# A change to a kernel

A Trainium2 kernel in raw Bass. Each change is traced through the code before it is run; then its result is given, and at the end why.

## The inputs

From the reference program:

~~~python
D_MODEL = 1024
BATCH = 1
SEQ = 256
DEPTH = 1
HEAD_DIM = 64
N_HEADS_MOBA = 8
N_HEADS_SB = 8
D_MOBA = N_HEADS_MOBA * HEAD_DIM
D_SB = N_HEADS_SB * HEAD_DIM
MOBA_BLOCK = 256
MOBA_TOP_K = 3
Q_CHUNK = 128
ROPE_THETA = 500000.0
ROPE_DIM = HEAD_DIM // 4
D_FF = 2816
FFN_RES = 0.5
EPS = 1e-6
D_IN = 3 * D_MOBA + 3 * D_SB + 2 * D_MODEL
NEG = -1e30
DEPTH_2 = 2
CHUNK = 64
N_MEM = 256
A_GROUPS = 4
A_GROUP_DIM = 128
A_WIDTH = A_GROUPS * A_GROUP_DIM
A_BLOCK = 128
FOX_HEADS = 8
FOX_HEAD_DIM = 64
FOX_WIDTH = FOX_HEADS * FOX_HEAD_DIM
Q_BLOCK = 128
POOL_WINDOWS = (2, 4, 8, 16)
POOL_GROUP_DIM = 128
POOL_WIDTH = len(POOL_WINDOWS) * POOL_GROUP_DIM
CONV_WIDTH = 512
CONV_K = 3
MIX_WIDTH = 1024
EVEN_IN = 2 * A_WIDTH + 3 * FOX_WIDTH + FOX_HEADS
ODD_IN = POOL_WIDTH + 3 * CONV_WIDTH
XA_HEADS = 4
XA_HEAD_DIM = 128
XA_WIDTH = XA_HEADS * XA_HEAD_DIM
D_FF_2 = -(-(8 * D_MODEL) // (3 * 256)) * 256
N_EVEN = (DEPTH_2 + 1) // 2
N_ODD = DEPTH_2 // 2
def setup_inputs(seed=0):
    out = dict(first_inputs(seed))
    for name, value in second_inputs(seed + 1).items():
        if name != "x":
            out[name + "_2"] = value
    return out
def setup_inputs(seed=0):
    import zlib
    import numpy as np
    out = dict(_drawn_inputs(seed))
    spreads = {}
    factors = {'b_gate': 8.0,
     'g_xa_2': 8.0,
     'g_mem_2': 5.558,
     'xa_gq_2': 8.0,
     'xa_gk_2': 8.0,
     'e_g_qn_2': 5.912,
     'e_g_kn_2': 5.207,
     'o_s_pool_2': 2.95}
    for name, (base, spread) in spreads.items():
        noise = np.random.default_rng([zlib.crc32(name.encode()), seed]).standard_normal(out[name].shape)
        drawn = base * np.exp(spread * noise) if base else spread * noise
        out[name] = __import__('jax').numpy.asarray(drawn.astype(out[name].dtype))
    for name, factor in factors.items():
        out[name] = (out[name] * factor).astype(out[name].dtype)
    return out
~~~

## The kernel

This version passes the check below. Parts that the changes do not touch are left out, as marked.

~~~python
from contextlib import ExitStack
import numpy as np
import concourse.bass as bass
from concourse import mybir
from concourse.alu_op_type import AluOpType as ALU
# ... lines 6 to 11 stand in the diff
T = 256
NT = T // P
D = 1024
KT = D // P
FF = 2816
FC = 256
NFC = FF // FC
NEG = -1e30
EPS = 1e-6
ROPE_HALF = 8
POOL_WINDOWS = (2, 4, 8, 16)
UNIT = 1024
NRAW = 3
NSPLIT = 6
WARM_UP = (8, 2)
LEAD = 4
STREAM = [("ffn0", 66), ("w_in", 40), ("branch_sb", 4), ("branch_moba", 4), ("w_out", 8),
          ("ffn1", 66), ("mem_k0", 4), ("mem_v0", 4), ("e_in", 20), ("mem_k1", 4), ("mem_v1", 4), ("e_out", 8),
          ("xq0", 4), ("xo0", 4), ("ffn2", 66), ("o_in", 16), ("o_out", 8), ("xq1", 4), ("xo1", 4), ("ffn3", 66)]
FIRST = {}
TOTAL = 0
# ... lines 33 to 86 left out
def two_block_kernel(nc, d, out):
    ctx = ExitStack()
    with ctx:
        def sb(name, shape, dt=F32):
            return ctx.enter_context(nc.sbuf_tensor("sb_" + name, shape, dt))
        def sem(name):
            return ctx.enter_context(nc.semaphore(name))
# ... lines 94 to 97 left out
        aTh = sb("aTh", [P, KT, T], F32R)
        aTl = sb("aTl", [P, KT, T], F32R)
        yTh = sb("yTh", [P, KT, T], F32R)
        yTl = sb("yTl", [P, KT, T], F32R)
        hTh = sb("hTh", [P, 2, T], F32R)
        hTl = sb("hTl", [P, 2, T], F32R)
# ... lines 104 to 109 left out
        scores = sb("scores", [P, 2, 384])
        probs = sb("probs", [P, 4, 512])
        probsT = sb("probsT", [P, 2, 512])
# ... lines 113 to 121 left out
        ws_raw = probs[:, 0, :].rearrange("p (g s) -> p g s", g=4)
# ... lines 123 to 139 left out
        logf = sb("logf", [P, NT, 8])
        logt = sb("logt", [P, NT, 8])
        pos_i = sb("pos_i", [P, NT], I32)
        pos_f = sb("pos_f", [P, NT])
        invf = sb("invf", [P, ROPE_HALF])
        ang = sb("ang", [P, NT, ROPE_HALF])
        turn = sb("turn", [P, NT, ROPE_HALF])
        turn_h = sb("turn_h", [P, NT, ROPE_HALF], F32R)
        turn_l = sb("turn_l", [P, NT, ROPE_HALF])
        turn_p = sb("turn_p", [P, NT, ROPE_HALF])
        sin_t = sb("sin_t", [P, NT, ROPE_HALF])
        cos_t = sb("cos_t", [P, NT, ROPE_HALF])
        zf = z[:, :, :, :].rearrange("p t m c -> p (t m c)")
        gf = gates[:, :, :].rearrange("p t c -> p (t c)")
        final_gain = zf[:, 0:D]
        gvB = z[:, 1, 5, :]
        mem_x = gf[:, 0:NT * D].rearrange("p (t c) -> p t c", t=NT)
        kTm = [gf[:, D * l:D * l + D].rearrange("p (h t) -> p h t", h=4) for l in range(2)]
        memT = gf[:, NT * D:].rearrange("p (k t) -> p k t", k=KT)
        band = gf[:, NT * D:NT * D + 4 * 384].rearrange("p (g t) -> p g t", g=4)
# ... lines 160 to 165 stand in the diff
        rope = shared[:, 1536:2048].rearrange("p (j h c) -> p j h c", j=4, h=16)
        aug = shared[:, :].rearrange("p (m t h c) -> p m t h c", m=2, t=NT, h=8)
        kz = [probs[:, 0:2, :], shared[:, 0:1024].rearrange("p (t c) -> p t c", t=NT)]
        vm = [vm0[:, :, :], shared[:, 1024:2048].rearrange("p (t c) -> p t c", t=NT)]
        qkf = qkT[:, :, :, :].rearrange("p m h t -> p (m h t)")
        augT = qkf[:, :].rearrange("p (m h t) -> p m h t", m=2, h=8)
        qTx = qkT[:, 0, :, :]
        poolT = qkT[:, 0, :, :]
        convT = qkT[:, 1, :, :]
        xgT = qkf[:, 2 * 1024:2 * 1024 + 4 * 258].rearrange("p (b t) -> p b t", b=4)
        bank = [ctx.enter_context(nc.psum_tensor(f"bank{i}", [P, 512], F32)) for i in range(8)]
        def kview(ap):
            return ap.rearrange("(k p) n -> p k n", p=P)
        ffn_w = [tuple(kview(d[n][l]) for n in names) for names, l in (
            (("ffn1_w_gate", "ffn1_w_up", "ffn1_w_down"), 0),
            (("ffn2_w_gate", "ffn2_w_up", "ffn2_w_down"), 0),
            (("w_gate_2", "w_up_2", "w_down_2"), 0),
            (("w_gate_2", "w_up_2", "w_down_2"), 1))]
        ffn_alpha = [0.5, 0.5, 1.0, 1.0]
        FFN_NORM = [0, 2, 5, 8]
# ... lines 186 to 189 left out
                     6: (7, COL["g_mix_2"] + 8), 7: (8, COL["g_xa_2"] + 8), 8: (9, COL["g_ffn_2"] + 8)}
        MEM1_FILL = 4
        AFTER_OUT = (2, 4, 5, 7, 8)
        loaded = [sem(f"loaded{i}") for i in range(NRAW)]
        high_done = sem("high_done")
        low_done = sem("low_done")
        units_used = sem("units_used")
        x_loaded = [sem(f"x_loaded{i}") for i in range(3)]
        first_loaded = sem("first_loaded")
        first_high = sem("first_high")
        first_low = sem("first_low")
        x_ready = sem("x_ready")
        x_pre = sem("x_pre")
        xt_psum = sem("xt_psum")
        a_high = sem("a_high")
        a_low = sem("a_low")
        ssq_done = sem("ssq_done")
        rstd_ready = sem("rstd_ready")
        silu_done = sem("silu_done")
        h_ready = sem("h_ready")
# ... lines 210 to 215 stand in the diff
        rows_set = sem("rows_set")
        gain_in = sem("gain_in")
        vecs_psum = sem("vecs_psum")
        m0_high = sem("m0_high")
        m0_low = sem("m0_low")
        km_psum = sem("km_psum")
        km_evac = [sem("km_evac_a"), sem("km_evac_d")]
        sb_gated = sem("sb_gated")
        vecs_ready = sem("vecs_ready")
        const_set = sem("const_set")
        pos_in = sem("pos_in")
        ang_ready = sem("ang_ready")
        cos_arg = sem("cos_arg")
        rope_tab = sem("rope_tab")
        rope_done = sem("rope_done")
        bias_in = sem("bias_in")
        small_in = sem("small_in")
        ws_in = sem("ws_in")
        ws_psum = sem("ws_psum")
        ws_copied = sem("ws_copied")
# ... lines 236 to 323 left out
        def head_cols(h):
            return slice(64 * h, 64 * h + 64)
        xv = d["x"][0].rearrange("(t p) c -> p t c", p=P)
        block = ctx.enter_context(nc.Block())
        @block.sync
        def _(sp):
            def free_raw(u, c=0):
                if u >= NRAW:
                    sp.wait_ge(low_done, u - NRAW + 1 + 6 * c)
            def load_square(u, w, k0, n0):
                free_raw(u)
                for j in range(2):
                    sp.dma_start(raw[:, u % NRAW, 512 * j:512 * j + 512],
                                 w[:, k0 + j, n0:n0 + 512]).then_inc(loaded[u % NRAW], 16)
            def load_chunk(u, w, n0, kts=KT):
                for i in range(kts // 2):
                    load_square(u + i, w, 2 * i, n0)
            def load_quarters(u, w):
                for i, (kq, h) in enumerate(QUARTERS):
                    free_raw(u + i)
                    for j in range(2):
# ... lines 345 to 354 stand in the diff
                free_raw(u, c)
                for j in range(2):
                    sp.dma_start(raw[:, u % NRAW, 512 * j:512 * j + 512],
                                 ffn_w[f][2][:, bass.ds(k, 1), 512 * j:512 * j + 512])\
                      .then_inc(loaded[u % NRAW], 16)
            def load_ffn(f):
                u = FIRST[f"ffn{f}"]
                for i in range(4):
                    if f == 0 and i == 0:
                        load_first_unit()
                    else:
# ... lines 366 to 378 stand in the diff
                        sp.dma_start(raw[:, 0, 512 * k + FC * g:512 * k + FC * g + FC], ffn_w[0][g][:, k, 0:FC])\
                          .then_inc(first_loaded if k == 0 else loaded[0], 16)
            sp.dma_start(x[:, :, 0:T], xv[:, :, 0:T]).then_inc(x_loaded[0], 16)
            load_ffn(0)
            w_in, w_sb, w_mo = kview(d["w_in"][0]), kview(d["w_branch_sb"][0]), kview(d["w_branch_moba"][0])
            w_o = kview(d["w_out"][0])
            for m, n0 in enumerate(W_IN_COLS):
                load_chunk(FIRST["w_in"] + 4 * m, w_in, n0)
            for n in range(2):
                load_chunk(FIRST["branch_sb"] + 2 * n, w_sb, 512 * n, 4)
            for i, (n, g) in enumerate(OUT_MOBA):
                load_square(FIRST["branch_moba"] + i, w_mo, 2 * g, 512 * n)
            for i, (n, g) in enumerate(OUT_8):
                load_square(FIRST["w_out"] + i, w_o, 2 * g, 512 * n)
            load_ffn(1)
            e_in, e_out = kview(d["e_w_in_2"][0]), kview(d["e_w_out_2"][0])
            wkv = [kview(d["xa_wkv_2"][l]) for l in range(2)]
            wq = [kview(d["xa_wq_2"][l]) for l in range(2)]
            wo = [kview(d["xa_wo_2"][l]) for l in range(2)]
            load_chunk(FIRST["mem_k0"], wkv[0], 0)
# ... lines 399 to 419 left out
            for n in range(2):
                for t in range(NT):
                    sp.wait_ge(x_ready, 32 + 2 * n + t + 1)
                    sp.dma_start(ov[:, t, 512 * n:512 * n + 512], x[:, t, 512 * n:512 * n + 512])\
                      .then_inc(stored, 16)
            sp.wait_ge(stored, 64)
        @block.gpsimd
        def _(pool):
# ... lines 428 to 476 left out
            for _ in range(2):
                link(pool.tensor_scalar(turn[:], ang[:], float(1.0 / (2.0 * np.pi)), MAGIC, ALU.mult, ALU.add))
                link(pool.tensor_scalar(turn[:], turn[:], MAGIC, None, ALU.subtract))
                link(pool.tensor_copy(turn_h[:], turn[:]))
                link(pool.tensor_tensor(turn_l[:], turn[:], turn_h[:].bitcast(F32), ALU.subtract))
                for part in two_pi_parts():
                    for n_part in (turn_h[:].bitcast(F32), turn_l[:]):
                        link(pool.tensor_scalar(turn_p[:], n_part, part, None, ALU.mult))
                        link(pool.tensor_tensor(ang[:], ang[:], turn_p[:], ALU.subtract))
# ... lines 486 to 522 left out
        def _(act):
# ... lines 524 to 528 left out
            def copy(dst, src, scale=1.0):
                return act.activation(dst, src, ACT.Copy, scale=scale)
            def split(u, c=0):
                u = u + LEAD
                if isinstance(c, int):
                    u, c = u + 6 * c, 0
                    if u >= TOTAL:
                        return
                act.wait_ge(loaded[u % NRAW], 32 * (u // NRAW + 1) + 64 * c)
                if u >= NSPLIT:
                    act.wait_ge(units_used, u - NSPLIT + 1 + 6 * c)
                copy(wh[:, u % NSPLIT, :], raw[:, u % NRAW, :]).then_inc(high_done, 1)
# ... lines 541 to 543 left out
            def xt_high_pair(norm, g):
                col = NORM_FILL[norm][1]
                act.wait_ge(xt_psum, 4 * norm + g + 1)
                for j in range(2):
                    copy(aTh[:, 2 * g + j, :], bank[6 + g % 2][:, T * j:T * j + T],
                         vecs[:, col + 2 * g + j:col + 2 * g + j + 1]).then_inc(a_high, 1)
            def xt_high(norm, half):
                for g in (2 * half, 2 * half + 1):
                    xt_high_pair(norm, g)
            squares = [0]
            def junk_free():
                if squares[0]:
                    act.wait_ge(ssq_done, squares[0])
            def token_ssq(stat, src):
                for t in range(NT):
                    junk_free()
                    squares[0] += 1
                    act.activation(junk[:], src[:, t, :], ACT.Square,
                                   accum_out=ssq[:, 2 * stat + t:2 * stat + t + 1]).then_inc(ssq_done, 1)
            def rs(stat, t):
                return rstd[:, 2 * stat + t:2 * stat + t + 1]
            def rstd_known(stat):
                act.wait_ge(rstd_ready, RSTD_ORDER[stat] + 1)
            def load_tables(number):
                act.add_instruction(mybir.InstLoadActFuncSet(name=nc.get_next_instruction_name(), act_func_set_id=number))
            def ffn(f, tail=None):
                u, norm = FIRST[f"ffn{f}"], FFN_NORM[f]
                def silu_step(c, first_bank=0):
# ... lines 572 to 588 stand in the diff
                        split(u - 1)
                    xt_high(norm, 1)
                split(u)
                token_ssq(norm, x)
                load_tables(SILU_SET)
                split(u + 1)
                rstd_known(norm)
# ... lines 596 to 605 stand in the diff
            act.dma_start(ident[:], d["c_ident"]).then_inc(ident_in, 16)
            act.dma_start(gain_rows, d["ffn1_norm"][0].rearrange("(k p) -> k p", p=P)).then_inc(gain_in, 16)
            act.dma_start(x[:, :, T:512], xv[:, :, T:512]).then_inc(x_loaded[1], 16)
            load_tables(SILU_SET)
            act.wait_ge(vecs_psum, 1)
            copy(vecs[:, 0:KT], bank[2][:, 0:KT]).then_inc(vecs_ready, 1)
            act.wait_ge(vecs_ready, 1)
            xt_high_pair(0, 0)
            act.wait_ge(first_loaded, 32)
            copy(wh[:, 0, 0:512], raw[:, 0, 0:512]).then_inc(first_high, 1)
            act.wait_ge(loaded[0], 32)
            copy(wh[:, 0, 512:UNIT], raw[:, 0, 512:UNIT]).then_inc(high_done, 1)
            xt_high_pair(0, 1)
            splits(1 - LEAD, 2)
            xt_high(0, 1)
            split(3 - LEAD)
            def rest_of_vecs():
                act.wait_ge(vecs_psum, 2)
                copy(vecs[:, KT:NCOL], bank[7][:, KT:NCOL]).then_inc(vecs_ready, 1)
                act.wait_ge(vecs_ready, 2)
            ffn(0, rest_of_vecs)
# ... lines 627 to 637 left out
            copy(wsT[:, :, :], bank[4][:, :]).then_inc(ws_copied, 1)
            splits(u0 + 1, 3)
            rstd_known(1)
            def qt_evac(at, k, scale):
                act.wait_ge(at.qt_psum, 2 * k + 1)
                copy(qkT[:, k, 0:2, :], bank[6][:, :], scale).then_inc(at.qt_evac_a, 1)
            for m in range(6):
# ... lines 645 to 659 left out
                copy(z[:, 0, m, :], bank[W_IN_BANKS[m]][:, :], rs(1, 0)).then_inc(mix_evac_a, 1)
            def scores_step(at, heads, i):
                kind, _ = heads[i]
                act.wait_ge(at.s_read, i + 1)
                if kind == "sb":
                    s = soft[:, i % 2, :]
                    link(act.activation(s, scores[:, i % 2, :], ACT.Abs))
# ... lines 667 to 671 left out
                for t, (a, b) in enumerate(((0, P), (P, 3 * P))):
                    ins = act.activation(probs[:, i % 4, a:b], scores[:, i % 2, a:b], ACT.Exp,
                                         bias=rneg[:, i % 2, t:t + 1], accum_out=rsum[:, i % 2, t:t + 1])
                ins.then_inc(at.sm_exp, 1)
            def stick_step(at, heads, i):
# ... lines 677 to 681 left out
                act.activation(probs[:, i % 4, 0:384], scores[:, i % 2, :], ACT.Exp).then_inc(at.sb_probs, 1)
            def pt_step(at, i, width, src=bank[6]):
# ... lines 684 to 686 left out
                copy(probsT[:, i % 2, 0:width], src[:, 0:width]).then_inc(at.pt_evac, 1)
            def y_step(at, i, kt0):
# ... lines 689 to 692 left out
                copy(yTh[:, kt0 + j, :], bank[7][:, T * (j % 2):T * (j % 2) + T]).then_inc(at.y_high, 1)
# ... lines 694 to 715 left out
            def merged_high(half):
                for g in (2 * half, 2 * half + 1):
                    act.wait_ge(mgt_psum, g + 1)
                    copy(yTh[:, 2 * g:2 * g + 2, :], bank[MERGED_BANKS[g]][:, :]).then_inc(mgt_high, 1)
# ... lines 720 to 723 left out
            def memory_high():
                for g in (0, 2):
                    act.wait_ge(mt_psum, g + 1)
                    copy(memT[:, 2 * g:2 * g + 2, :], bank[MEM_BANKS[g]][:, :]).then_inc(mt_evac[0], 1)
                for k in range(KT):
                    act.wait_ge(mt_evac[k // 2 % 2], k // 4 + 1)
                    col = COL["g_mem_2"] + k
                    copy(yTh[:, k, :], memT[:, k, :], vecs[:, col:col + 1]).then_inc(m0_high, 1)
# ... lines 732 to 736 left out
            def evac(n_units, bank_, stat, dst, done, func=ACT.Copy, tiles=(0,)):
                act.wait_ge(units_used, n_units)
                for t in tiles:
                    ins = act.activation(dst[:, t, :], bank[bank_ + t][:, :], func, scale=rs(stat, t))
                ins.then_inc(done, 1)
            head_squares_n = [0]
            def head_squares(src, done, dst=junk[:]):
                for sem_, n in done:
                    act.wait_ge(sem_, n)
# ... lines 746 to 749 left out
                act.activation(dst.rearrange("p (t c) -> p t c", t=NT), src, ACT.Square).then_inc(sq_done, 1)
            def km_high(l):
                act.wait_ge(km_psum, 2 * l + 1)
                copy(kTm[l][:, 0:2, :], bank[6][:, :], vecs[:, COL["xa_gk_2"] + l:COL["xa_gk_2"] + l + 1])\
# ... lines 754 to 758 left out
            copy(wf_hl[:, :, 0:8], wf[:, :, :]).then_inc(wf_high, 1)
# ... lines 760 to 788 left out
            def aug_evac(m, g, gain):
                act.wait_ge(fox_at.qt_psum, 4 * m + g + 1)
                copy(augT[0:66, m, 2 * g:2 * g + 2, :], bank[6][0:66, :], vecs[0:66, gain:gain + 1])\
# ... lines 792 to 803 left out
            def memory_high_1(i):
                act.wait_ge(units_used, u0 + 17 + i)
                for k in (2 * i, 2 * i + 1):
                    col = COL["g_mem_2"] + KT + k
                    copy(aTh[:, k, :], memT[:, k, :], vecs[:, col:col + 1]).then_inc(a_high, 1)
# ... lines 809 to 814 left out
            for g in range(2):
                act.wait_ge(ya_psum, g + 1)
                copy(yTh[:, 2 * g:2 * g + 2, :], bank[6 + g][:, :]).then_inc(ya_high, 1)
# ... lines 818 to 828 left out
            def cross(l):
# ... lines 830 to 836 left out
                for h in range(2):
                    act.wait_ge(units_used, u + 3 + h)
                    c = slice(256 * h, 256 * h + 256)
                    copy(z[:, 0, 0, c], bank[4 - 4 * h][:, 0:256], rs(norm, 0)).then_inc(even_evac_a, 1)
                    head_squares(z[:, :, 0, c], ((even_evac_a, 6 + 2 * l + h), (even_evac_d, 4 + 2 * l + h)), junk[:, 0:512])
                    act.wait_ge(at.qt_psum, 2 * l + h + 1)
                    copy(qTx[:, 2 * h:2 * h + 2, :], bank[6 + h][:, :], vecs[:, COL["xa_gq_2"] + l:COL["xa_gq_2"] + l + 1])\
                        .then_inc(at.qt_evac_a, 1)
                for i in range(7):
# ... lines 846 to 849 left out
                    if i < 4:
                        act.wait_ge(at.s_read, 4 * l + i + 1)
                        for t in range(NT):
                            ins = act.activation(probs[:, i, T * t:T * t + T], bank[2 + i][:, T * t:T * t + T],
# ... lines 854 to 857 left out
                    if 3 <= i:
                        act.wait_ge(at.pv_psum, 4 * l + i - 2)
                        copy(yTh[:, i - 3, :], bank[XA_Y_BANKS[(i - 3) % 2]][:, 0:T]).then_inc(at.y_high, 1)
# ... lines 861 to 873 left out
            copy(poolT[:, 0:2, :], bank[4][:, :]).then_inc(pool_evac[0], 1)
            splits(u0 + 6, 2)
            for g in range(4):
                act.wait_ge(yc_psum, g // 2 + 1)
                copy(yTh[:, g, :], bank[6 + g // 2][:, T * (g % 2):T * (g % 2) + T],
# ... lines 879 to 884 left out
            copy(xgT[:, 0:2, 2:258], bank[4][:, :]).then_inc(xgt_evac[0], 1)
# ... lines 886 to 888 left out
            for g in range(2):
                act.wait_ge(yd_ready, g + 1)
                copy(yTh[:, 4 + 2 * g:6 + 2 * g, :], convT[:, 2 * g:2 * g + 2, :]).then_inc(yd_high, 1)
# ... lines 892 to 895 left out
        def _(dve):
# ... lines 897 to 903 left out
            def split(u, c=0):
                u = u + LEAD
                if isinstance(c, int):
                    u, c = u + 6 * c, 0
                    if u >= TOTAL:
                        return
                dve.wait_ge(high_done, u + 1 + 6 * c)
                dve.tensor_tensor(wl[:, u % NSPLIT, :], raw[:, u % NRAW, :],
                                  wh[:, u % NSPLIT, :].bitcast(F32), ALU.subtract).then_inc(low_done, 1)
# ... lines 913 to 915 left out
            def xt_low_pair(norm, g):
                fill, col = NORM_FILL[norm]
                dve.wait_ge(a_high, 8 * fill + 2 * g + 2)
                for j in range(2):
                    k = 2 * g + j
                    dve.scalar_tensor_tensor(aTl[:, k, :], bank[6 + g % 2][:, T * j:T * j + T],
                                             vecs[:, col + k:col + k + 1], aTh[:, k, :].bitcast(F32),
                                             ALU.mult, ALU.subtract).then_inc(a_low, 1)
# ... lines 924 to 926 left out
            def hand_over(alpha, banks, ready, done, norm, last_units):
# ... lines 928 to 932 left out
                for half in range(2):
                    if half == 0 and ready[0] == ready[1]:
                        sem_, n = ready[0]
                        dve.wait_ge(sem_, n)
# ... lines 937 to 939 left out
                    else:
                        for t in range(NT):
                            sem_, n = ready[2 * half + t]
                            dve.wait_ge(sem_, n)
                            update(half, t, 0, 512).then_inc(done, 1)
                    if left:
                        split(left.pop(0))
                    if norm is not None:
                        xt_low(norm, half)
                for u in left:
                    split(u)
            def hand_over_units(first, n_first, n_second, banks, norm, n_left=1):
                a, b = (units_used, FIRST[first] + n_first), (units_used, FIRST[first] + n_second)
                hand_over(1.0, banks, [a, a, b, b], x_ready, norm,
                          range(FIRST[first] + n_second - n_left, FIRST[first] + n_second))
            def ffn(f, done, norm_after, tail=None):
                u, norm = FIRST[f"ffn{f}"], FFN_NORM[f]
                def mul_step(c, first_bank=0):
                    for t in range(NT):
                        dve.wait_ge(silu_done, 2 * NFC * f + t + 1 + 2 * c)
                        dve.scalar_tensor_tensor(hid[:, t, :], bank[first_bank + t][:, FC:2 * FC], rs(norm, t),
                                                 silu[:, t, :], ALU.mult, ALU.mult).then_inc(h_ready, 1)
# ... lines 962 to 981 stand in the diff
                hand_over(ffn_alpha[f], [2, 4], [(acc_done, 3 * f + 1), (acc_done, 3 * f + 2), (acc_done, 3 * f + 3),
                                                 (units_used, u + 66)], done, norm_after, [u + 65])
            dve.wait_ge(vecs_ready, 1)
            xt_low_pair(0, 0)
            dve.wait_ge(first_high, 1)
            dve.tensor_tensor(wl[:, 0, 0:512], raw[:, 0, 0:512], wh[:, 0, 0:512].bitcast(F32), ALU.subtract)\
               .then_inc(first_low, 1)
            dve.wait_ge(high_done, 1)
            dve.tensor_tensor(wl[:, 0, 512:UNIT], raw[:, 0, 512:UNIT], wh[:, 0, 512:UNIT].bitcast(F32), ALU.subtract)\
               .then_inc(low_done, 1)
            xt_low_pair(0, 1)
            splits(1 - LEAD, 2)
            xt_low(0, 1)
            split(3 - LEAD)
            def rest_of_vecs():
                dve.wait_ge(vecs_ready, 2)
                col = COL["e_g_qn_2"]
                link(dve.tensor_scalar(vecs[0:64, col:col + 1], vecs[0:64, col:col + 1], 0.125, None, ALU.mult))
            ffn(0, x_ready, 1, rest_of_vecs)
            u0 = FIRST["w_in"]
            dve.wait_ge(rstd_ready, RSTD_ORDER[1] + 1)
            dve.wait_ge(consts_in, 48)
            def evac(n_units, bank_, stat, dst, done):
                dve.wait_ge(units_used, n_units)
                dve.tensor_scalar(dst[:, 1, :], bank[bank_ + 1][:, :], rs(stat, 1), None, ALU.mult).then_inc(done, 1)
# ... lines 1007 to 1010 left out
            def rotate():
# ... lines 1012 to 1014 left out
                for t in range(NT):
# ... lines 1016 to 1023 left out
                    dve.tensor_tensor(x1, rope[:, 0], rope[:, 1], ALU.subtract)
# ... lines 1025 to 1044 left out
            def scores_step(at, heads, i):
# ... lines 1046 to 1055 left out
                s = scores[:, i % 2, :]
# ... lines 1057 to 1063 left out
            def weights_step(at, heads, i):
                kind, _ = heads[i]
                n_sb = sum(k == "sb" for k, _ in heads)
                if kind == "sb":
                    s, q = scores[:, i % 2, :], sp_sum
# ... lines 1069 to 1074 left out
                    dve.tensor_tensor(s, s, csum[:, :], ALU.subtract).then_inc(at.arg_done, 1)
# ... lines 1076 to 1078 left out
                for t, (a, b) in enumerate(((0, P), (P, 384))):
                    ins = dve.tensor_scalar(probs[:, i % 4, a:b], probs[:, i % 4, a:b], rinv[:, i % 2, t:t + 1], None, ALU.mult)
                ins.then_inc(at.sm_probs, 1)
            def y_step(at, i, kt0):
# ... lines 1083 to 1086 left out
                dve.tensor_tensor(yTl[:, kt0 + j, :], bank[7][:, T * (j % 2):T * (j % 2) + T],
                                  yTh[:, kt0 + j, :].bitcast(F32), ALU.subtract).then_inc(at.y_low, 1)
# ... lines 1089 to 1128 left out
            def merged_low(half):
                for g in (2 * half, 2 * half + 1):
                    dve.wait_ge(mgt_high, g + 1)
                    dve.tensor_tensor(yTl[:, 2 * g:2 * g + 2, :], bank[MERGED_BANKS[g]][:, :],
                                      yTh[:, 2 * g:2 * g + 2, :].bitcast(F32), ALU.subtract).then_inc(mgt_low, 1)
# ... lines 1134 to 1142 left out
            def memory_low():
# ... lines 1144 to 1147 left out
                for k in range(KT):
                    dve.wait_ge(m0_high, k + 1)
                    col = COL["g_mem_2"] + k
                    dve.scalar_tensor_tensor(yTl[:, k, :], memT[:, k, :], vecs[:, col:col + 1],
                                             yTh[:, k, :].bitcast(F32), ALU.mult, ALU.subtract).then_inc(m0_low, 1)
# ... lines 1153 to 1168 left out
            def head_scale(n, slot, heads, src, dst):
# ... lines 1170 to 1173 left out
                for t in range(NT):
                    ins = dve.tensor_tensor(dst[:, t], s[:, t], r[:, t, :].unsqueeze(2).broadcast_to([P, heads, w]), ALU.mult)
# ... lines 1176 to 1184 left out
            dve.tensor_tensor(wf_hl[:, :, 8:16], wf[:, :, :], wf_hl[:, :, 0:8].bitcast(F32), ALU.subtract).then_inc(wf_low, 1)
# ... lines 1186 to 1213 left out
            dve.scalar_tensor_tensor(logf[:, :, :], logf[:, :, :], 0.0, logt[:, :, :], ALU.min, ALU.subtract).then_inc(f_ready, 1)
# ... lines 1215 to 1243 left out
            def memory_low_1(i):
                for k in (2 * i, 2 * i + 1):
                    col = COL["g_mem_2"] + KT + k
                    dve.wait_ge(a_high, 8 * MEM1_FILL + k + 1)
                    dve.scalar_tensor_tensor(aTl[:, k, :], memT[:, k, :], vecs[:, col:col + 1],
                                             aTh[:, k, :].bitcast(F32), ALU.mult, ALU.subtract).then_inc(a_low, 1)
# ... lines 1250 to 1266 left out
            for g in range(2):
                dve.wait_ge(ya_high, g + 1)
                dve.tensor_tensor(yTl[:, 2 * g:2 * g + 2, :], bank[6 + g][:, :], yTh[:, 2 * g:2 * g + 2, :].bitcast(F32),
                                  ALU.subtract).then_inc(ya_low, 1)
# ... lines 1271 to 1286 left out
            def cross(l):
# ... lines 1288 to 1299 left out
                for i in range(7):
# ... lines 1301 to 1310 left out
                    if 1 <= i < 5:
# ... lines 1312 to 1314 left out
                        for t in range(NT):
                            p = probs[:, j, T * t:T * t + T]
# ... lines 1317 to 1320 left out
                    for j in {4: (0, 1), 5: (2,), 6: (3,)}.get(i, ()):
                        dve.wait_ge(at.y_high, 4 * l + j + 1)
                        dve.tensor_tensor(yTl[:, j, :], bank[XA_Y_BANKS[j % 2]][:, 0:T], yTh[:, j, :].bitcast(F32),
                                          ALU.subtract).then_inc(at.y_low, 1)
# ... lines 1325 to 1338 left out
            for g in range(4):
                dve.wait_ge(yc_high, 2 * (g // 2) + 2)
                dve.scalar_tensor_tensor(yTl[:, g, :], bank[6 + g // 2][:, T * (g % 2):T * (g % 2) + T],
                                         vecs[:, COL["o_s_pool_2"] + g:COL["o_s_pool_2"] + g + 1],
                                         yTh[:, g, :].bitcast(F32), ALU.mult, ALU.subtract).then_inc(yc_low, 1)
# ... lines 1344 to 1369 left out
            for g in range(2):
                dve.wait_ge(yd_high, g + 1)
                dve.tensor_tensor(yTl[:, 4 + 2 * g:6 + 2 * g, :], convT[:, 2 * g:2 * g + 2, :],
                                  yTh[:, 4 + 2 * g:6 + 2 * g, :].bitcast(F32), ALU.subtract).then_inc(yd_low, 1)
# ... lines 1374 to 1378 left out
        def _(pe):
            def tok(t):
                return slice(P * t, P * t + P)
            def products(dst, lh, ll, w_hi, w_lo, start, stop):
                pe.matmul(dst, lh, w_hi, start=start, stop=False)
                pe.matmul(dst, lh, w_lo, start=False, stop=False)
                return pe.matmul(dst, ll, w_hi, start=False, stop=stop)
            def square(u, k0, lh, ll, banks, start, stop, c=0, halfway=None):
                pe.wait_ge(low_done, u + 1 + 6 * c)
                order = [(j, t) for j in range(2) for t in range(NT)]
                for j, t in order:
                    if (j, t) == (1, 0) and halfway is not None:
# ... lines 1391 to 1395 left out
            def first_unit():
                for k in range(2):
# ... lines 1398 to 1402 left out
                    for t in range(NT):
                        pe.matmul(bank[FFN_FIRST_BANK[0] + t][:, :], aTh[:, k, tok(t)], wh[:, 0, w], start=k == 0, stop=False)
                    for t in range(NT):
                        pe.matmul(bank[FFN_FIRST_BANK[0] + t][:, :], aTl[:, k, tok(t)], wh[:, 0, w], start=False, stop=False)
                    pe.wait_ge(first_low if k == 0 else low_done, 1)
                    for t in range(NT):
                        ins = pe.matmul(bank[FFN_FIRST_BANK[0] + t][:, :], aTh[:, k, tok(t)], wl[:, 0, w], start=False, stop=False)
                ins.then_inc(units_used, 1)
            def chunk(u, banks, ready=None, lh=aTh, ll=aTl, before=None, begun=0):
                for i in range(begun, 4):
                    if before is not None and i in before:
                        before[i]()
                    second = None
                    if ready is not None:
                        sem_, n = ready
                        if i == 0:
                            pe.wait_ge(sem_, n + 1)
                            second = lambda: pe.wait_ge(sem_, n + 2)
                        else:
                            pe.wait_ge(sem_, n + 2 * i + 2)
                    square(u + i, 2 * i, lh, ll, banks, i == 0, i == 3, halfway=second)
            def transposes(dst, tiles):
                for j in range(2):
                    for t in range(NT):
                        ins = pe.transpose(dst[:, T * j + P * t:T * j + P * t + P], tiles(j, t), ident[:])
# ... lines 1428 to 1445 left out
            def ffn(f, norm_after, middle=None, late=None):
                u, norm = FIRST[f"ffn{f}"], FFN_NORM[f]
                acc = [[bank[2 + 2 * n + t] for n in range(2)] for t in range(NT)]
                def transpose_hidden(c):
                    for t in range(NT):
                        pe.wait_ge(h_ready, 2 * NFC * f + t + 1 + 2 * c)
                        for j in range(2):
                            ins = pe.transpose(bank[6][:, T * j + P * t:T * j + P * t + P], hid[:, t, tok(j)], ident[:])
                    ins.then_inc(ht_psum, 1)
                def down(u_slot, k, n, t, start, stop, high, low):
                    w = slice(512 * n, 512 * n + 512)
                    return products(acc[t][n][:, :], high[:, k, tok(t)], low[:, k, tok(t)],
                                    wh[:, u_slot % NSPLIT, w], wl[:, u_slot % NSPLIT, w], start, stop)
                def gate_up(c, halfway=None):
                    for i in range(4):
                        if i == 2 and halfway is not None:
                            halfway()
                        square(u + 4 + i, 2 * i, aTh, aTl, 0, i == 0, i == 3, c)
                def down_unit(c, k, start=False):
                    pe.wait_ge(low_done, u + 9 + k + 6 * c)
                    for n in range(2):
                        for t in range(NT):
                            ins = down(u + 8 + k, k, n, t, start, False, hTh, hTl)
                    ins.then_inc(units_used, 1)
                if f == 0:
                    first_unit()
                chunk(u, FFN_FIRST_BANK[f], a_ready(norm), before={1: lambda: xt_half(norm, 1)}, begun=1 if f == 0 else 0)
                gate_up(0, lambda: transpose_hidden(0))
# ... lines 1474 to 1487 stand in the diff
                transpose_hidden(c + 1)
                if middle is not None:
                    middle()
                down_unit(c, 1)
                pe.wait_ge(ht_low, NFC * f + NFC)
                if late is not None:
                    late()
                pe.wait_ge(low_done, u + 66)
                for n in range(2):
                    for t in range(NT):
                        if n == 1 and t == 1 and norm_after is not None:
                            xt_half(norm_after, 0)
                        for k in range(2):
                            ins = down(u + 64 + k, k, n, t, False, k == 1, aTh[:, 6:8, :], aTl[:, 6:8, :])
                            if n == 1 and t == 1:
                                ins.then_inc(units_used, 1)
                        if n == 0 or t == 0:
                            ins.then_inc(acc_done, 1)
            def out_unit(name, order, i, banks, lh=yTh, ll=yTl, k0=0, halfway=None):
                n, g = order[i]
                last = max(pair for _, pair in order)
# ... lines 1509 to 1542 left out
            chunk(u0, 0, a_ready(1), before={1: lambda: xt_half(1, 1), 2: spatial_weights})
            chunk(u0 + 4, 2)
            pe.wait_ge(ws_copied, 1)
            chunk(u0 + 8, 4, before={2: lambda: qt(mix_at, 0, 0, lambda: evacuated(1))})
            chunk(u0 + 12, 0, before={2: lambda: qt(mix_at, 1, 1, lambda: evacuated(2))})
            chunk(u0 + 16, 2)
            evacuated(3)
            chunk(u0 + 20, 4, before={2: lambda: qt(mix_at, 2, 3, lambda: pe.wait_ge(rope_done, 1)),
# ... lines 1551 to 1558 left out
            def scores(at, heads, members):
# ... lines 1560 to 1567 left out
            def transpose_probs(at, heads, i):
# ... lines 1569 to 1575 left out
                for j in range(3):
                    ins = pe.transpose(bank[6][:, tok(j)], probs[:, i % 4, tok(j)], ident[:])
                ins.then_inc(at.pt_psum, 1)
            def outputs(at, heads, j, values):
# ... lines 1580 to 1584 left out
                for i in (2 * j, 2 * j + 1):
                    kind, h = heads[i]
                    r = slice(64 * (h % 2), 64 * (h % 2) + 64)
                    members.append((r, values(kind), head_cols(h), probsT[:, i % 2, :]))
# ... lines 1589 to 1593 left out
            def head_steps(at, heads, i, values, in_pairs=True):
                n = len(heads)
                if in_pairs and i < n and i % 2 == 0:
                    scores(at, heads, (i, i + 1))
                if not in_pairs and i < n:
                    scores(at, heads, (i,))
# ... lines 1600 to 1604 left out
            for i in range(20):
                if i < 16:
# ... lines 1607 to 1613 left out
                    square(u0 + 24 + i, 2 * (i % 4), aTh, aTl, W_IN_BANKS[m], i % 4 == 0, i % 4 == 3)
# ... lines 1615 to 1661 left out
            chunk(mk, 0, (m0_low, 0), yTh, yTl)
            pe.wait_ge(x_pre, 2)
            chunk(mk + 4, 2, None, yTh, yTl, before={1: lambda: xt_half(3, 0), 2: lambda: xt_half(3, 1)})
# ... lines 1665 to 1667 left out
            chunk(u0, 4, a_ready(3))
            pe.wait_ge(wf_low, 1)
            for k in range(KT):
                w = wf_hl_flat[:, 16 * k:16 * k + P]
                pe.matmul(bank[6][:, 0:T], w, aTh[:, k, :], start=k == 0, stop=False)
                ins = pe.matmul(bank[6][:, 0:T], w, aTl[:, k, :], start=False, stop=k == KT - 1)
            ins.then_inc(f_psum, 1)
            def forget_sum():
                pe.wait_ge(f_copied, 1)
                for t in range(NT):
                    dst = bank[6][:, T + 8 * t:T + 8 * t + 8]
                    pe.matmul(dst, fT[:, tok(t)], ident[0:16, 0:8], start=True, stop=False)
                    ins = pe.matmul(dst, fT[:, tok(t)], ident[0:16, 8:16], start=False, stop=True)
# ... lines 1681 to 1712 left out
            chunk(u0 + 4, 0, before={1: forget_sum, 2: km_first})
            pe.wait_ge(memv_evac_a, 1)
            pe.wait_ge(memv_evac_d, 1)
            chunk(u0 + 8, 2, before={2: cumulate})
            even_evacuated(1, 1)
            chunk(u0 + 12, 4, before={1: lambda: aug_t(0, (0, 1)), 2: lambda: aug_t(0, (2, 3)),
                                      3: lambda: aug_t(1, (0, 1))})
            even_evacuated(2, 2)
            chunk(u0 + 16, 0, before={0: lambda: aug_t(1, (2, 3)), 2: spatial})
            for i in range(12):
                if i == 0:
# ... lines 1724 to 1726 left out
                    scores(fox_at, FOX_HEADS, (0,))
# ... lines 1728 to 1730 left out
                if i < 4:
                    pe.wait_ge(a_low, 8 * MEM1_FILL + 2 * i + 2)
                    square(FIRST["mem_k1"] + i, 2 * i, aTh, aTl, 2, i == 0, i == 3)
                elif i < 8:
                    if i == 4:
                        even_evacuated(5, 3)
                    square(FIRST["mem_v1"] + i - 4, 2 * (i - 4), aTh, aTl, 0, i == 4, i == 7)
# ... lines 1738 to 1760 left out
            def cross(l):
# ... lines 1762 to 1766 left out
                for i, (kq, h) in enumerate(QUARTERS):
# ... lines 1768 to 1770 left out
                    for k in range(4):
# ... lines 1772 to 1776 left out
                        for t in range(NT):
                            ins = products(bank[4 - 4 * h + t][:, 0:256], aTh[:, 4 * kq + k, tok(t)], aTl[:, 4 * kq + k, tok(t)],
# ... lines 1779 to 1781 left out
                for i in range(7):
# ... lines 1783 to 1793 left out
                    if 2 <= i < 6:
# ... lines 1795 to 1798 left out
                        for k in range(2):
                            for t in range(NT):
                                ins = pe.transpose(bank[XA_T_BANKS[j % 2]][:, T * k + P * t:T * k + P * t + P],
                                                   probs[:, j, T * t + P * k:T * t + P * k + P], ident[:])
                        ins.then_inc(at.pt_psum, 1)
                    if 3 <= i:
# ... lines 1805 to 1808 left out
                        for k in range(2):
                            ins = pe.matmul(bank[XA_Y_BANKS[j % 2]][:, 0:T], vm[l][:, k, tok(j)], probsT[:, j % 2, T * k:T * k + T],
# ... lines 1811 to 1847 left out
            chunk(u0, 0, a_ready(6), before={1: lambda: xt_half(6, 1)})
            chunk(u0 + 4, 2, before={1: pool, 3: pool_maps})
            chunk(u0 + 8, 0)
            odd_evacuated(2)
            chunk(u0 + 12, 2, before={2: gated_input})
# ... lines 1853 to 1885 left out
~~~

## The check

Each version is built for the chip and then run in the instruction-level simulator with its race detector on. The run must end, and the outputs must be finite and agree with the reference within bounds. A version can fail by a data race, a semaphore race, a deadlock, NaN or inf, wrong values, a read of memory that it has not written, or a refusal by the build. The simulator fills memory that was never written with NaN and refuses most reads of bytes that still belong to an earlier tile. The race detector takes semaphore waits and drains, with what follows from them, as order. Queue order serves between TensorE's matmuls and transposes, except in the row-tile case below; on another engine it does not order a compute instruction's write after an earlier compute instruction's read, whatever the distance. It also counts as data races, when nothing orders them, two engines on one PSUM bank and 32-partition quadrant, reads included; two matmuls from different row tiles of one tiling mode into one bank and quadrant; and two Pool instructions in which different Q7 cores both read or both write the same 16 partitions, the cores being counted from each operand's start partition. A wait on an engine's compute instruction covers its earlier compute instructions. Most reads of SBUF or PSUM bytes last written under another tensor's name are refused, padding included.

## Change 1, to the kernel above

~~~diff
--- before.py
+++ after.py
@@ -6,6 +6,7 @@
 F32 = mybir.dt.float32
 F32R = mybir.dt.float32r
 I32 = mybir.dt.int32
+U16 = mybir.dt.uint16
 ACT = mybir.ActivationFunctionType
 AX = mybir.AxisListType
 P = 128
@@ -160,6 +161,11 @@
         wpool = gf[:, NT * D + 4 * 384:].rearrange("p (g d) -> p g d", g=4)
         gain_rows = scores[0:KT, 0, 0:P]
         hid = scores[:, :, 0:FC]
+        hid_halves = scores[:, :, :].bitcast(U16).rearrange("p t (c h) -> p h t c", h=2)[:, :, :, 0:FC]
+        planes = probs[:, 2, :].bitcast(U16)
+        planesT = probs[:, 3, :].bitcast(U16)
+        hT = probsT[:, 0, :].rearrange("p (k t) -> p k t", k=2)
+        hT_halves = probsT[:, 0, :].bitcast(U16).rearrange("p (k t r h) -> p h k t r", k=2, t=NT, h=2)
         soft = shared[:, 0:768].rearrange("p (s c) -> p s c", s=2)
         csum = shared[:, 768:1152]
         sp_sum = shared[:, 1152:1536]
@@ -210,6 +216,9 @@
         ht_psum = sem("ht_psum")
         ht_high = sem("ht_high")
         ht_low = sem("ht_low")
+        planes_done = sem("planes_done")
+        planes_turned = sem("planes_turned")
+        hT_joined = sem("hT_joined")
         acc_done = sem("acc_done")
         consts_in = sem("consts_in")
         rows_in = sem("rows_in")
@@ -345,10 +354,13 @@
                         dst = raw[:, (u + i) % NRAW, 512 * j:512 * j + 512].rearrange("p (k n) -> p k n", k=2)
                         k0 = 4 * kq + 2 * j
                         sp.dma_start(dst, w[:, k0:k0 + 2, 256 * h:256 * h + 256]).then_inc(loaded[(u + i) % NRAW], 16)
-            def load_gate_up(u, f, i, chunk, c=0):
+            def load_gate_up(u, f, i, chunk, c=0, between=None):
                 free_raw(u, c)
                 dst = raw[:, u % NRAW, :].rearrange("p (k g n) -> p g k n", k=2, g=2)
                 for g in range(2):
+                    if g == 1 and between is not None:
+                        sem_, n = between
+                        sp.wait_ge(sem_, n)
                     sp.dma_start(dst[:, g], ffn_w[f][g][:, 2 * i:2 * i + 2, bass.ds(FC * chunk, FC)])\
                       .then_inc(loaded[u % NRAW], 16)
             def load_down(u, f, k, c=0):
@@ -366,13 +378,25 @@
                         load_gate_up(u + i, f, i, 0)
                     if f == 0 and i == 1:
                         sp.dma_start(x[:, :, 512:D], xv[:, :, 512:D]).then_inc(x_loaded[2], 16)
-                with sp.Fori(0, NFC - 1, 1) as c:
+                def turn_hidden():
+                    sp.dma_start_transpose(planesT.rearrange("p (b r) -> p b r", r=P), planes).then_inc(planes_turned, 16)
+                def load_pass(c, turn=None):
                     for i in range(4):
-                        load_gate_up(u + 4 + i, f, i, c + 1, c)
+                        if i == 2 and turn is not None:
+                            load_gate_up(u + 4 + i, f, i, c + 1, c, (planes_done, (NFC - 2) * f + turn))
+                            turn_hidden()
+                        else:
+                            load_gate_up(u + 4 + i, f, i, c + 1, c)
                     for k in range(2):
                         load_down(u + 8 + k, f, 2 * c + k, c)
+                load_pass(0)
+                load_pass(1)
+                with sp.Fori(2, NFC - 1, 1) as c:
+                    load_pass(c, c - 1)
                 for k in range(2):
                     load_down(u + 64 + k, f, 2 * (NFC - 1) + k)
+                sp.wait_ge(planes_done, (NFC - 2) * (f + 1))
+                turn_hidden()
             def load_first_unit():
                 for k in range(2):
                     for g in range(2):
@@ -572,17 +596,29 @@
                     for t in range(NT):
                         act.activation(silu[:, t, :], bank[first_bank + t][:, 0:FC], ACT.Silu, scale=rs(norm, t))\
                            .then_inc(silu_done, 1)
-                def ht_step(c, dst):
-                    act.wait_ge(ht_psum, NFC * f + c + 1)
+                def ht_step(n, dst):
+                    act.wait_ge(ht_psum, 2 * f + n)
                     copy(dst, bank[6][:, :]).then_inc(ht_high, 1)
-                def body(c, dst):
+                def planes_step(c):
+                    act.wait_ge(h_ready, 2 * NFC * f + 2 + 2 * c)
+                    act.wait_ge(planes_turned, 16 * ((NFC - 2) * f - 1) + 16 * c)
+                    for h in range(2):
+                        ins = copy(planes.rearrange("p (h t c) -> p h t c", h=2, t=NT)[:, h], hid_halves[:, h])
+                    ins.then_inc(planes_done, 1)
+                def turned_step(c):
+                    act.wait_ge(hT_joined, (NFC - 2) * f + c)
+                    copy(hTh[:, :, :], hT).then_inc(ht_high, 1)
+                def body(c, turned, tail_chunk=False):
                     for i in range(4):
                         split(u + 4 + i, c)
+                    if turned:
+                        turned_step(c)
                     act.wait_ge(units_used, u + 8 + 6 * c)
                     silu_step(c + 1)
+                    if not tail_chunk:
+                        planes_step(c + 1)
                     for i in range(2):
                         split(u + 8 + i, c)
-                    ht_step(c + 1, dst)
                 if f > 0:
                     xt_high(norm, 0)
                     if f > 1:
@@ -596,10 +632,12 @@
                 act.wait_ge(units_used, u + 4)
                 silu_step(0, FFN_FIRST_BANK[f])
                 splits(u + 2, 2)
-                ht_step(0, hTh[:, :, :])
-                with act.Fori(0, NFC - 2, 1) as c:
-                    body(c, hTh[:, :, :])
-                body(NFC - 2, aTh[:, 6:8, :])
+                ht_step(1, hTh[:, :, :])
+                body(0, False)
+                with act.Fori(1, NFC - 2, 1) as c:
+                    body(c, True)
+                body(NFC - 2, True, True)
+                ht_step(2, aTh[:, 6:8, :])
                 if tail is not None:
                     tail()
                 splits(u + 64, 2)
@@ -962,20 +1000,35 @@
                 def ht_step(c, low, high):
                     dve.wait_ge(ht_high, NFC * f + c + 1)
                     dve.tensor_tensor(low, bank[6][:, :], high.bitcast(F32), ALU.subtract).then_inc(ht_low, 1)
-                def body(c, low, high):
-                    for i in range(4):
+                def join_step(c):
+                    dve.wait_ge(planes_turned, 16 * (NFC - 2) * f + 16 * c)
+                    turned = planesT.rearrange("p (h t k r) -> p h k t r", h=2, t=NT, k=2)
+                    for h in range(2):
+                        ins = dve.tensor_copy(hT_halves[:, h], turned[:, h])
+                    ins.then_inc(hT_joined, 1)
+                def turned_step(c):
+                    dve.wait_ge(ht_high, NFC * f + c + 1)
+                    dve.tensor_tensor(hTl[:, :, :], hT, hTh[:, :, :].bitcast(F32), ALU.subtract).then_inc(ht_low, 1)
+                def body(c, turned):
+                    for i in range(3):
                         split(u + 4 + i, c)
+                    if turned:
+                        join_step(c)
+                    split(u + 7, c)
+                    if turned:
+                        turned_step(c)
                     mul_step(c + 1)
                     for i in range(2):
                         split(u + 8 + i, c)
-                    ht_step(c + 1, low, high)
                 splits(u, 2)
                 mul_step(0, FFN_FIRST_BANK[f])
                 splits(u + 2, 2)
                 ht_step(0, hTl[:, :, :], hTh[:, :, :])
-                with dve.Fori(0, NFC - 2, 1) as c:
-                    body(c, hTl[:, :, :], hTh[:, :, :])
-                body(NFC - 2, aTl[:, 6:8, :], aTh[:, 6:8, :])
+                body(0, False)
+                with dve.Fori(1, NFC - 2, 1) as c:
+                    body(c, True)
+                body(NFC - 2, True)
+                ht_step(NFC - 1, aTl[:, 6:8, :], aTh[:, 6:8, :])
                 if tail is not None:
                     tail()
                 split(u + 64)
@@ -1474,14 +1527,14 @@
                 pe.wait_ge(ht_low, NFC * f + 1)
                 down_unit(0, 0, True)
                 down_unit(0, 1)
-                transpose_hidden(1)
                 with pe.Fori(1, NFC - 2, 1) as c:
+                    pe.wait_ge(h_ready, 2 * NFC * f + 2 + 2 * c)
                     gate_up(c)
                     pe.wait_ge(ht_low, NFC * f + 1 + c)
                     for k in range(2):
                         down_unit(c, k)
-                    transpose_hidden(c + 1)
                 c = NFC - 2
+                pe.wait_ge(h_ready, 2 * NFC * f + 2 + 2 * c)
                 gate_up(c)
                 pe.wait_ge(ht_low, NFC * f + 1 + c)
                 down_unit(c, 0)
~~~

### Trace

1. The hunks, in order.
   - `U16` is added.
   - New views: `hid_halves` on `scores`; `planes` on `probs[:, 2]`; `planesT` on `probs[:, 3]`; `hT` and `hT_halves` on `probsT[:, 0]`.
   - New semaphores: `planes_done`, `planes_turned`, `hT_joined`.
   - SP: `load_gate_up` gains `between`. Passes 0 and 1 are peeled, passes 2..9 loop, and a DMA transpose is issued once per turned chunk.
   - ACT: `ht_step` now counts two `ht_psum` per FFN. `planes_step` and `turned_step` are added.
   - DVE: `join_step` and `turned_step` are added, and the per-chunk `ht_step` goes.
   - PE: `transpose_hidden` stays only for chunks 0 and 10. An `h_ready` wait stands before each later `gate_up`.

2. Do the shapes agree? `scores` as U16 is [P,2,768]; with h=2 that gives c=384, cut to 256. `planes` holds 512·2 = 1024 halfwords = h2·t2·c256. The transpose views `planesT` as [128,8,128], with block b = (h,t,k). Then `planesT[p,b,r]` = `planes[r,128b+p]`, so hidden index 128k+p of tile t goes to `turned[h][p,k,t,r]`. `hT_halves` orders (k t r h) with r = 1024/8 = 128, and the low half goes back to h=0. As F32, `hT` is [P,2,256] in the layout that `hTh` needs. Both halves fill all 2048 bytes, so no word is left unwritten.

3. Are the operands legal and exact? ACT and DVE copy uint16 to uint16 in SBUF. Even computed in fp32, integers up to 65535 are below 2^24, so the bits survive. The DVE write goes to SBUF, so the narrow PSUM rule is not involved. The Trainium skill's DMA page asks a DMA transpose for HWDGE, an SBUF destination, 2-byte elements, a partition count that is a multiple of 16 and 32-byte alignment. SP, U16 and 128 partitions satisfy the first four. The offsets 4096 and 6144 are multiples of 32; the base of `probs` is not printed. All printed transposes issue from SP, each after the previous one has landed (step 6).

4. Counts with NFC=11. `planes_step` runs from `body(0)` to `body(8)`, for chunks 1..9, nine per FFN, matching `(NFC - 2) * f`. SP turns chunks 1..8 in passes 2..9 (`c - 1`) and chunk 9 after the last down loads, where it waits for 9(f+1). Joins run c=1..9. `ht_high` gets 1 + 9 + 1 = 11, and `ht_low` gets the same, so `NFC * f + c + 1` and PE's `NFC * f + 1 + c` hold. PE increments `ht_psum` for chunks 0 and 10, matched by 2f+1 and 2f+2. For f=0, chunk 1, the `planes_turned` threshold is -16+16 = 0; for f=1 it is 144, all the turns of FFN 0.

5. Removed `transpose_hidden(c)` also held `h_ready` before `gate_up` overwrote banks 0 and 1. Does anything replace it? `pe.wait_ge(h_ready, 2 * NFC * f + 2 + 2 * c)` stands before `gate_up(c)` in the loop and before c=9. `gate_up(0)` keeps its halfway transpose, which waits for chunk 0. The same wait lets ACT rewrite `silu`: `silu_step(c + 1)` waits for `units_used` u+8+6c, which is after `gate_up(c)`.

6. Overwrites of `hid`, `planes` and `planesT`.
   - `hid`: DVE `mul_step(c+1)` waits for `silu_done` of chunk c+1. ACT issued `planes_step(c)` before that silu, and a wait on an engine's compute instruction covers its earlier compute ones.
   - `planes`: `planes_step(c)` waits until turn c-1 has landed, so the DMA's read is over. The next turn waits for `planes_done`, hence no two turns are in flight on `planes_turned`.
   - `planesT`: turn c+1 waits for `planes_done` of c+1. In ACT's `body(c)` that follows `turned_step(c)`, which waits for `hT_joined` of c. The read is therefore over.

7. `hT` needs more care: DVE `join_step(c+1)` overwrites what DVE `turned_step(c)` read, and DVE queue order gives no such ordering. Before that join, DVE runs `split(u+4, c+1)`, unit U = u+14+6c with LEAD=4. It waits for `high_done`, whose ACT split waited for `units_used` ≥ U-5 = u+9+6c. That count is reached by `down_unit(c, 0)`, which comes after PE's wait on `ht_low` of c, the increment of that DVE read. For c=1 the unit is u+20 and the threshold u+15, first down unit u+14. The chain closes. Within one trip, DVE reads its joined bytes after `ht_high`, which ACT raised after `hT_joined`.

8. `hTh` and `hTl`: before `turned_step(c)`, ACT's fourth split demands u+6+6c used units. Both down units of c-1 finish at u+4+6c, so PE has finished reading. DVE's write of `hTl` follows `ht_high`.

9. Can the new waits form a cycle? First turned trip, c=1: DVE splits u+14, u+15, u+16, then joins. SP must have reached turn 1 in pass 2, at unit u+18. `free_raw` there wants `low_done` u+16, given by the split of u+15. Then SP waits for `planes_done` 1, from ACT `body(0)`, which needs units only through u+11. ACT's splits through u+17 precede its `turned_step(1)`; u+17 is loaded at i=1 of pass 2, before the SP wait. ACT reaches them since u+17 needs `units_used` u+12, and PE's `gate_up(1)` needs `low_done` u+14 and `h_ready` 1, both from DVE `body(0)`. No cycle is found.

10. A middle trip, c=5: turn 5 is in pass 6 at u+42 and needs `low_done` u+40. DVE has split u+38..u+40, reaching u+41 before its join. Last trip, c=9: DVE splits u+62..u+64 and joins; loading u+65 wants only `low_done` u+63. Turn 9 then needs `planes_done` from `body(8)`. ACT needs u+65 at most, loaded before the turn, and its lead splits u+66 and u+67 come after. For f=3 these return at `TOTAL`.

11. `probs` and `probsT` between phases: `ws_raw` and `kz[0]` take `probs` slots 0 and 1 only. Heads and cross use slots 2 and 3 of `probs` and slot 0 of `probsT`, in phases before or after an FFN. The new ACT writes follow ACT's earlier waits in those phases, and later ACT writes follow `hT_joined`, which covers DMA read and join. Some aliases stand in omitted lines; they cannot be judged here.

12. Bank 6 at the tail: `transpose_hidden(10)` follows the `ht_low` wait for chunk 0, after which no chunk touches bank 6 until then. `aTh[:, 6:8]` is written after `units_used` u+62, when `gate_up(9)` is done.

13. No fault is found. The riskiest new access is the join's overwrite of `hT`, closed by `act.wait_ge(units_used, u - NSPLIT + 1 + 6 * c)` through PE's `ht_low` wait. What remains is whether the builder accepts the folded transpose output and where `probs` begins. The forecast is a pass.

Verdict before the run: it passes the check (chance of passing: 79 in 100).

### Result

The version passed the check. It also gave the right result on a Trainium2 chip.

## Why change 1 passed

A near version failed with a data race:

~~~text
PsumBankConflict: PSUM bank conflict (core 0): PE WRITE(bank0) and the earlier Activation READ(bank0) both use PSUM bank 0, partitions 0-31, and nothing orders them: the earlier instruction is Activation instruction #31 and engine PE is only synchronized with Activation instructions through #29.
Prior Instruction I-1313 : ACT Activation wait:S[units_used]>=8 out=[dt.float32@sb_junk_set:[[1024, 128], [1, 256]]] in=[dt.float32@bank0_set:[[512, 128], [1, 256]], 0, dt.float32@sb_rstd_set:[[24, 128], [1, 1]], 0] func=ActivationFunctionType.Silu  update:S[silu_done]++1
[cut]
~~~

From that version to this one:

~~~diff
--- before.py
+++ after.py
@@ -394,8 +394,8 @@
                 with sp.Fori(2, NFC - 1, 1) as c:
                     load_pass(c, c - 1)
+                for k in range(2):
+                    load_down(u + 64 + k, f, 2 * (NFC - 1) + k)
                 sp.wait_ge(planes_done, (NFC - 2) * (f + 1))
                 turn_hidden()
-                for k in range(2):
-                    load_down(u + 64 + k, f, 2 * (NFC - 1) + k)
             def load_first_unit():
                 for k in range(2):
@@ -610,10 +610,8 @@
                     copy(hTh[:, :, :], hT).then_inc(ht_high, 1)
                 def body(c, turned, tail_chunk=False):
-                    for i in range(2):
+                    for i in range(4):
                         split(u + 4 + i, c)
                     if turned:
                         turned_step(c)
-                    for i in range(2, 4):
-                        split(u + 4 + i, c)
                     act.wait_ge(units_used, u + 8 + 6 * c)
                     silu_step(c + 1)
@@ -1013,12 +1011,11 @@
                     dve.tensor_tensor(hTl[:, :, :], hT, hTh[:, :, :].bitcast(F32), ALU.subtract).then_inc(ht_low, 1)
                 def body(c, turned):
-                    split(u + 4, c)
+                    for i in range(3):
+                        split(u + 4 + i, c)
                     if turned:
                         join_step(c)
-                    split(u + 5, c)
-                    split(u + 6, c)
+                    split(u + 7, c)
                     if turned:
                         turned_step(c)
-                    split(u + 7, c)
                     mul_step(c + 1)
                     for i in range(2):
@@ -1532,4 +1529,5 @@
                 down_unit(0, 1)
                 with pe.Fori(1, NFC - 2, 1) as c:
+                    pe.wait_ge(h_ready, 2 * NFC * f + 2 + 2 * c)
                     gate_up(c)
                     pe.wait_ge(ht_low, NFC * f + 1 + c)
@@ -1537,4 +1535,5 @@
                         down_unit(c, k)
                 c = NFC - 2
+                pe.wait_ge(h_ready, 2 * NFC * f + 2 + 2 * c)
                 gate_up(c)
                 pe.wait_ge(ht_low, NFC * f + 1 + c)
~~~

The easiest place to break was PE's reuse of bank 0 for the next chunk. The old loop ended each trip with `transpose_hidden(c + 1)`, whose `h_ready` waits also kept `gate_up` off banks 0 and 1 until ACT and DVE had read them. The change removes that call for chunks 1 to 9 and puts back `pe.wait_ge(h_ready, 2 * NFC * f + 2 + 2 * c)`.

The near version lacks both waits. Its message names ACT's Silu with `wait:S[units_used]>=8`, which is `silu_step(1)` in FFN 0. The PE writer is not named, but is likely the start of `gate_up(1)`. That write needs only `low_done` u+11, and DVE supplies it by its third split in `body(0)`, that of u+10, ahead of `mul_step(1)`. The `ht_low` wait before it concerns chunk 0. So nothing orders the Silu read.

With the wait, PE needs `h_ready` 4. `mul_step(1)` raises it after `silu_done` 4, so both engines' reads are covered. The deciding rule is that two engines on one PSUM bank and quadrant must be ordered. The message and the Trainium skill's PSUM page agree on it. The chip run of this version was right; the near version on a chip is not run.

The trace in hindsight. Step 5 decided it: it listed the `h_ready` wait lost with `transpose_hidden(c)` and found its replacement before `gate_up(c)`.

Step 9 is false at "`h_ready` 1": for c=1 the threshold is 22f + 4, so 4 in FFN 0. Its conclusion stands, since `mul_step(1)` supplies the fourth increment.

Step 3 left the base of `probs` open, step 11 rested on left-out aliases, and step 5 leaned on the unprinted `FFN_FIRST_BANK` for chunk 0. The pass and the right chip result settle the folded transpose output, for this placement.

To carry over. When a change moves a PE transpose to another engine, list every wait that went with it and check that each PSUM bank PE next overwrites still waits for all its readers.
